# A change to a kernel

A Trainium2 kernel in raw Bass. Each change is traced through the code before it is run; then its result is given, and at the end why.

## The inputs

From the reference program:

~~~python
D_MODEL = 1024
BATCH = 1
SEQ = 128
DEPTH = 1
DEC_BATCH = 1
DEC_SEQ = 1024
PAST_LEN = 128
GRID_W = 64
EPS = 1e-6
NEG_INF = -1e30
NA_HEADS = 6
NA_DIM = 64
NA_WIDTH = NA_HEADS * NA_DIM
NA_ROWS = 8
NA_COLS = 16
NA_QBLOCK = 16
NA_KBLOCK = 32
RPB_ROWS = 2 * NA_ROWS - 1
RPB_COLS = 2 * NA_COLS - 1
CTX_QBLOCK = 128
ML_HEADS = 4
ML_DIM = 96
ML_WIDTH = ML_HEADS * ML_DIM
ML_CHUNK = 64
ML_FORGET_BIAS = 3.0
POOL_WINDOWS = (2, 4, 8, 16)
POOL_GROUPS = 4
POOL_DIM = 64
POOL_WIDTH = POOL_GROUPS * POOL_DIM
MIX_WIDTH = NA_WIDTH + ML_WIDTH + POOL_WIDTH
N_GATE_COLS = 4 * ML_HEADS
IN_COLS = 3 * NA_WIDTH + 4 * ML_WIDTH + N_GATE_COLS + POOL_WIDTH
N_EXPERTS = 16
N_EXPERT_GROUPS = 4
EXPERTS_PER_GROUP = N_EXPERTS // N_EXPERT_GROUPS
TOP_K = 2
D_EXPERT = 512
ADA_DIM = 6 * D_MODEL
kernel_name = 'hybrid_na_mlstm_pool_moe_diffusion_step'
~~~

The reference program's inputs, by name, type and shape:

~~~text
x_prompt: float32 [1, 128, 1024]
x_sample: float32 [1, 1024, 1024]
cache_k_attn: float32 [1, 1, 128, 6, 64]
cache_v_attn: float32 [1, 1, 128, 6, 64]
state_mlstm_C: float32 [1, 1, 2, 4, 96, 96]
state_mlstm_n: float32 [1, 1, 2, 4, 96]
state_mlstm_m: float32 [1, 1, 2, 4]
c: float32 [1, 1024]
c_ctx: float32 [1024]
w_ada: float32 [1, 1024, 6144]
b_ada: float32 [1, 6144]
norm1: float32 [1, 1024]
w_in: float32 [1, 1024, 2960]
b_in: float32 [1, 2960]
rpb: float32 [1, 6, 15, 31]
ml_norm: float32 [1, 384]
w_pool: float32 [1, 4, 64, 64]
pool_scale: float32 [1, 256]
w_out: float32 [1, 1024, 1024]
norm2: float32 [1, 1024]
w_router: float32 [1024, 16]
b_router: float32 [16]
w_gate: float32 [1, 16, 1024, 512]
w_up: float32 [1, 16, 1024, 512]
w_down: float32 [1, 16, 512, 1024]
final_norm: float32 [1024]
~~~

## The kernel

This version passes the check below. Parts that the changes do not touch are left out, as marked.

~~~python
from contextlib import ExitStack
import numpy as np
import concourse.bass as bass
from concourse import mybir
F32 = mybir.dt.float32
U32 = mybir.dt.uint32
I32 = mybir.dt.int32
ALU = mybir.AluOpType
ACT = mybir.ActivationFunctionType
AX = mybir.AxisListType
P = 128
D = 1024
KD = D // P
LAT, CTX = 1024, 128
TOK = LAT + CTX
NT = TOK // P
# ... lines 17 to 19 left out
BANK = 512
SB_COLUMNS = 52992
HEADS, HD = 6, 64
AW = HEADS * HD
GRID_W, ROWS = 64, 16
KROWS, KCOLS = 8, 16
EDGE_SLOTS = 14
INNER_ROWS = 10
TAB_SLOTS = EDGE_SLOTS + INNER_ROWS
RPB_R, RPB_C = 15, 31
PADW = 2 * GRID_W - 1
MH, MD = 4, 96
MW = MH * MD
MA = MD + 1
# ... lines 34 to 37 left out
C_QA, C_KA, C_VA = 0, AW, 2 * AW
C_QB = 3 * AW
C_KB, C_VB, C_OB, C_TAIL = C_QB + MW, C_QB + 2 * MW, C_QB + 3 * MW, C_QB + 4 * MW
TAIL = N_GATES + PW
NE, EG, EPG, DF = 16, 4, 4, 512
# ... lines 43 to 54 left out
        self.engine, self.sem, self.n = engine, sem, 0
    def add(self, instruction):
        instruction.then_inc(self.sem, 1)
        self.n = self.n + 1
        return instruction
    def settle(self):
        self.engine.wait_ge(self.sem, self.n)
    def link(self, instruction):
        self.add(instruction)
        self.settle()
class Arena:
    def __init__(self, tensor, columns):
        self.tensor, self.columns, self.at, self.high = tensor, columns, 0, 0
    def take(self, shape, rows=P):
        n = int(np.prod(shape))
        a = self.tensor[0:rows, self.at:self.at + n]
        self.at += n
        self.high = max(self.high, self.at)
        assert self.at <= self.columns, (self.at, self.columns)
        if len(shape) == 2:
            a = a.rearrange("p (a b) -> p a b", a=shape[0])
        if len(shape) == 3:
            a = a.rearrange("p (a b c) -> p a b c", a=shape[0], b=shape[1])
        return a
def bc(ap, shape):
    return ap.to_broadcast(list(shape))
def program(nc, x_all, cache_k, cache_v, state_C, state_n, state_m, c_both, w_ada, b_ada, norm1, w_in, b_in,
# ... lines 82 to 85 left out
    with ctx, nc.allow_non_contiguous_dma(reason="biases, states and modulation inputs as columns"):
        sb = ctx.enter_context(nc.sbuf_tensor("sb", [P, SB_COLUMNS], F32))
        ps = ctx.enter_context(nc.psum_tensor("ps", [P, 8 * BANK], F32))
        ar = Arena(sb, SB_COLUMNS)
        def sem(name):
            return ctx.enter_context(nc.semaphore(name))
        def bank(n, cols=BANK, at=0):
            return ps[:, n * BANK + at:n * BANK + at + cols]
        mod_rows = nc.dram_tensor("mod_rows", [2, 6 * D], F32, kind="Internal").ap()
        rpb_rows = nc.dram_tensor("rpb_rows", [HEADS * RPB_R, GRID_W, PADW], F32, kind="Internal").ap()
# ... lines 96 to 98 left out
        ident = ar.take([P])
        gate = [ar.take([NT]) for _ in range(2)]
# ... lines 101 to 104 left out
        ss2, ln2, y2, t2 = (ar.take([NT]) for _ in range(4))
# ... lines 106 to 112 left out
        og = sb[:, ar.columns:ar.columns + NT * MW].rearrange("p (t n) -> p t n", t=NT)
        start_h = ar.at
        ar.take([KD, TOK])
        mark_h = ar.at
        x_res = ar.take([NT, D])
# ... lines 118 to 128 left out
        ada_loaded = [sem(f"ada_loaded{s}") for s in range(2)]
# ... lines 130 to 133 left out
        x_loaded = sem("x_loaded")
# ... lines 135 to 162 left out
        with nc.Block() as block:
            @block.sync
            def _(sp):
                for v in range(2):
                    sp.dma_start(cc[:, v, :], c_both[v].rearrange("(k p) -> p k", p=P)).then_inc(c_ready, 16)
                sp.dma_start(brow[0:2], bass.AP(b_ada.tensor, 0, [[0, 2], [1, 6 * D]])).then_inc(c_ready, 16)
                for v, n in enumerate((norm1, norm2)):
                    sp.dma_start(nrow[0:2, v], bass.AP(n.tensor, 0, [[0, 2], [1, D]])).then_inc(c_ready, 16)
# ... lines 171 to 176 left out
            def _(act):
                st = Steps(act, act_mod)
# ... lines 179 to 187 stand in the diff
                    st.add(nc.scalar.activation(sq_junk, x_res[:, t, :], ACT.Square, accum_out=ss[:, t:t + 1]))
                st.settle()
# ... lines 190 to 192 left out
                nc.scalar.activation(y0, lnv, ACT.Exp, scale=-0.5).then_inc(guess_ready, 1)
# ... lines 194 to 214 left out
        def mod_row(part):
            return bass.AP(mod_rows.tensor, part * D, [[0, P], [6 * D, 2], [1, D]])
# ... lines 217 to 221 left out
        def norm_stage(tag, x, rinv, rows_of, nat, outT, sp_more=None, pe_more=None, dve_more=None, dve_last=None, pool_more=None, pe_first=None, dve_first=None, rows=None):
# ... lines 223 to 230 left out
            nat_ready, turned, copied, dve_s = (sem(tag + n) for n in ("nat_ready", "turned", "copied", "dve"))
            nat_of = lambda t: two[t % 2] if ring else nat[:, t, :]
            with nc.Block() as block:
# ... lines 234 to 271 left out
                def _(pe):
                    if pe_first:
                        pe_first(pe)
                    for t in range(NT):
                        pe.wait_ge(nat_ready, t + 1)
                        if t >= 2:
                            pe.wait_ge(copied, t - 1)
# ... lines 279 to 283 left out
                        if pe_more:
                            pe_more(pe, t, copied)
            ar.at = mark
        hT = sb[:, start_h:mark_h].rearrange("p (k t) -> p k t", k=KD)
        FROM = EARLY_BLOCKS + AHEAD
        def rest_sp(sp):
# ... lines 290 to 295 stand in the diff
        def first_pe(pe):
# ... lines 297 to 306 left out
                read_ada(dve, FROM + t - 1)
# ... lines 308 to 313 stand in the diff
        qbT, kbT = ar.take([MH, TOK]), ar.take([MH, TOK])
        vb = ar.take([NT, MH, MA])
        gi, gf = ar.take([NT, 64]), ar.take([NT, 64])
        after_mlstm_in = ar.at
        qaT, kaT = ar.take([HEADS, TOK]), ar.take([3, TOK])
# ... lines 319 to 321 left out
        after_proj = ar.at
        wring = [ar.take([KD, AW]) for _ in range(2)]
        zero_tile = ar.take([D])
        mln = ar.take([MW])
# ... lines 326 to 332 stand in the diff
            if kind == "T":
                m = P if c0 < C_VA else MD
                for b in range(n // m):
                    units += [(g, b, m, t0, tn) for t0, tn in ((0, 512), (512, 512), (1024, 128))]
# ... lines 337 to 343 stand in the diff
        with nc.Block() as block:
            @block.sync
            def _(sp):
                src = w_in.rearrange("(k p) n -> p k n", p=P)
                sp.dma_start(mln, bass.AP(ml_norm.tensor, 0, [[0, P], [1, MW]])).then_inc(bias_loaded, 16)
                sp.dma_start(bias_a, b_in[0:2 * AW].rearrange("(b p) -> p b", p=P)).then_inc(bias_loaded, 16)
                sp.dma_start(bias_b[0:MD], b_in[C_QB:C_QB + 2 * MW].rearrange("(b p) -> p b", p=MD)).then_inc(bias_loaded, 16)
                for c0, at in ofs.items():
# ... lines 352 to 358 stand in the diff
            def _(pe):
                seen = set()
                for i, (g, b, m, t0, tn) in enumerate(units):
                    if g not in seen:
                        seen.add(g)
# ... lines 364 to 370 stand in the diff
                                                    hT[:, k, t0:t0 + tn], start=(k == 0), stop=(k == KD - 1))
                        else:
                            last = nc.tensor.matmul(bank(i % 8)[:, 0:m], hT[:, k, t0:t0 + P], w[:, k, 0:m],
                                                    start=(k == 0), stop=(k == KD - 1))
                    last.then_inc(proj_mm, 1)
            @block.gpsimd
            def _(pool):
# ... lines 378 to 384 left out
                with pool.Fori(MIN_TILES, N_SLOT_TILES) as j:
                    pool.dma_start(slot_y[bass.ds(j * P, P), :], zero_tile).then_inc(slots_zeroed, 16)
# ... lines 387 to 393 stand in the diff
                st = Steps(dve, dve_proj)
                dve.wait_ge(bias_loaded, 16 * 7)
                dve.wait_ge(sig_in, 4)
                for i, (g, b, m, t0, tn) in enumerate(units):
# ... lines 398 to 400 left out
                    if groups[g][0] == "T":
                        if c0 < C_VA:
                            dst, bias = (qaT if c0 == C_QA else kaT), bias_a[:, (c0 // P) + b:(c0 // P) + b + 1]
                            scale = HD ** -0.5 if c0 == C_QA else 1.0
                        else:
                            col = (0 if c0 == C_QB else MH) + b
                            dst, bias = (qbT if c0 == C_QB else kbT), bias_b[0:MD, col:col + 1]
                            scale = float(MD) ** -0.5 if c0 == C_QB else 1.0
# ... lines 409 to 415 left out
                    else:
# ... lines 417 to 424 left out
                        else:
                            for dst, at in ((gi, 0), (gf, MH)):
                                for way in range(2):
                                    c = at + 2 * MH * way
                                    st.add(nc.vector.tensor_tensor(dst[:, b, 32 * way:32 * way + MH], p[:, c:c + MH],
# ... lines 430 to 438 stand in the diff
                        st.link(nc.vector.tensor_tensor(o, o, mln, ALU.mult))
        ar.at = start_h
        mix = ar.take([NT, D])
        ar.at = after_proj
        mark = ar.at
        band = ar.take([PG * 6, P])
# ... lines 445 to 450 stand in the diff
                return [(t, 3)]
# ... lines 452 to 457 left out
        with nc.Block() as block:
            @block.sync
            def _(sp):
# ... lines 461 to 466 stand in the diff
                for t in range(NT + 1):
# ... lines 468 to 494 left out
            def _(dve):
                for t in range(NT):
                    dve.wait_ge(pool_y, t + 1)
# ... lines 498 to 511 stand in the diff
        for h in range(HEADS):
            for t in range(NT):
                if t == CTX_TILE:
                    att.append((h, t, None, 0, 0))
                elif 2 * t in LOCALS:
# ... lines 517 to 543 stand in the diff
                        stored[0] += 16
            @block.gpsimd
            def _(pool):
                pool.wait_ge(att_in, 48)
                for h in range(HEADS):
                    pool.wait_ge(tab_in[h % 2], 64 * (h // 2 + 1))
                    nc.gpsimd.tensor_tensor(tab[h % 2], tab[h % 2], winmask, ALU.add).then_inc(tab_ready, 1)
# ... lines 551 to 555 left out
            def _(pe):
                pe.wait_ge(att_in, 48)
# ... lines 558 to 672 left out
        ar.at = after_mlstm_in
        cols = ar.take([NT, 4, 64])
        decay = ar.take([8, NT])
        selm = ar.take([8, P])
        r1 = ar.take([TOK])
        keep = ar.at
        ar_top = Arena(sb, ar.columns)
        ar_top.at = ar.columns - 8 * TOK - NT * MW
        ar.columns = ar_top.at
        giT, gfT, bT, mT, reset, w1, w2 = (ar.take([TOK]) for _ in range(7))
        sw = ar_top.take([8, NT, P])
        knat = ar_top.take([NT, MW])
        kq_mm, kq_cp, kn_turned, kn_cp = sem("kq_mm"), sem("kq_copied"), sem("k_turned"), sem("k_copied")
# ... lines 686 to 697 stand in the diff
                    sp.dma_start(m0[32 * way:32 * way + MH], state_m[way, :, None]).then_inc(g_in, 16)
                sp.wait_ge(ml_gates, 8)
                sp.dma_start(out_m[0, :, None], mT[0:MH, TOK - 1:TOK]).then_inc(out_stored, 16)
# ... lines 701 to 737 left out
            def _(act):
# ... lines 739 to 746 left out
                for t in range(NT):
                    act.wait_ge(kn_turned, t + 1)
                    nc.scalar.activation(knat[:, t, :], bank(3 + 4 * (t % 2))[:, 0:MW], ACT.Copy).then_inc(kn_cp, 1)
                act.wait_ge(a_rdy, 1)
                nc.scalar.activation(w1[0:64], w1[0:64], ACT.Exp).then_inc(e_rdy, 1)
                nc.scalar.activation(w2[0:64], w2[0:64], ACT.Exp).then_inc(e_rdy, 1)
                nc.scalar.activation(gfT[0:64], mT[0:64], ACT.Exp, scale=-1.0).then_inc(e_rdy, 1)
            @block.vector
# ... lines 755 to 760 stand in the diff
                dve.wait_ge(g_copied, 2)
# ... lines 762 to 764 left out
                dve.wait_ge(g_in, 64)
                st.add(nc.vector.tensor_tensor_scan(bT[FW], reset[FW], gfT[FW], 0.0, ALU.mult, ALU.add))
                st.add(nc.vector.tensor_tensor_scan(bT[BW][:, ::-1], reset[BW][:, ::-1], gfT[BW][:, ::-1], 0.0, ALU.mult, ALU.add))
                for seg, init in ((slice(0, LAT), True), (slice(LAT, TOK), False)):
                    for rows, way in ((FW, 0), (BW, 1)):
                        o, a, b = (x[rows, seg] for x in (mT, gfT, giT))
                        if way:
# ... lines 772 to 777 stand in the diff
                v3 = lambda x, rows: x[rows].rearrange("p (c t) -> p c t", c=NT)
# ... lines 779 to 793 left out
                st.add(nc.vector.tensor_copy(cols, ps[:, 0:NT * 256].rearrange("p (t n r) -> p t n r", t=NT, n=4)))
                dve.wait_ge(dec_mm, 1)
# ... lines 796 to 801 stand in the diff
        sm_in, am_rdy, bc_mm, ew_add, ew_exp, sw_rdy = (sem(n) for n in (
            "scanmask_in", "a_masked", "weights_mm", "weights_added", "weights_exp", "sw_ready"))
        row_order = [MH * way + h for h in range(MH) for way in (1, 0)]
        def a_col(t, way, h0=0, n=1):
            return cols[:, t, 0, 32 * way + h0:32 * way + h0 + n]
        with nc.Block() as block:
# ... lines 808 to 813 stand in the diff
                for n, r in enumerate(row_order):
                    way, h = divmod(r, MH)
                    if n >= 2:
                        pool.wait_ge(ew_add, n - 1)
                    nc.gpsimd.tensor_tensor(am[n % 2], bc(scanmask[:, way:way + 1, :], (P, NT, P)),
                                            bc(cols[:, :, 0, 32 * way + h:32 * way + h + 1], (P, NT, P)), ALU.add).then_inc(am_rdy, 1)
            @block.tensor
            def _(pe):
                for n, r in enumerate(row_order):
                    if n >= 2:
# ... lines 824 to 830 stand in the diff
                for n in range(8):
                    act.wait_ge(ew_add, n + 1)
                    nc.scalar.activation(ew[n % 2], ew[n % 2], ACT.Exp).then_inc(ew_exp, 1)
            @block.vector
            def _(dve):
                def add(n):
                    dve.wait_ge(bc_mm, n + 1)
                    dve.wait_ge(am_rdy, n + 1)
                    if n >= 2:
                        dve.wait_ge(sw_rdy, n - 1)
                    src = ps[:, 4 * (n % 2) * BANK:4 * (n % 2) * BANK + TOK].rearrange("p (c t) -> p c t", c=NT)
                    nc.vector.tensor_tensor(ew[n % 2], src, am[n % 2], ALU.add).then_inc(ew_add, 1)
                add(0)
                for n, r in enumerate(row_order):
# ... lines 845 to 847 left out
                    if n:
# ... lines 849 to 855 stand in the diff
        dn = ar.take([MH])
# ... lines 857 to 865 stand in the diff
            order += [(c, 0), (7 - c, 1)]
        hb = mix[:, :, AW:AW + MW]
        def whole_after(t):
            return 1 + max(i for i, (u, _) in enumerate(order) if u == t)
# ... lines 870 to 878 stand in the diff
                    sp.dma_start(out_n[way].rearrange("h d -> d h"), cctx[0:MD, MH * way:MH * way + MH, MD]).then_inc(out_stored, 16)
# ... lines 880 to 882 left out
            def _(pool):
                for i, (t, way) in enumerate(order):
                    if i >= KW_RING:
                        pool.wait_ge(sc_mm, i - KW_RING + 1)
                    nc.gpsimd.tensor_tensor(kw[i % KW_RING].rearrange("p (h d) -> p h d", h=MH),
                                            knat[:, t, :].rearrange("p (h d) -> p h d", h=MH),
                                            bc(cols[:, t, 3, 32 * way:32 * way + MH][:, :, None], (P, MH, MD)), ALU.mult).then_inc(kw_rdy, 1)
            @block.tensor
            def _(pe):
                pe.wait_ge(c_in, 64)
                for i, (t, way) in enumerate(order):
                    pe.wait_ge(kw_rdy, i + 1)
# ... lines 895 to 917 left out
            def _(dve):
# ... lines 919 to 921 left out
                for i, (t, way) in enumerate(order):
                    b = 3 * (i % 2)
                    hs = slice(MH * way, MH * way + MH)
# ... lines 925 to 940 left out
                    if first:
                        nc.vector.tensor_tensor(dst, num[:, :, 0:MD], bc(dn[:, :, None], (P, MH, MD)), ALU.mult).then_inc(sc_used, 1)
                    else:
                        st.link(nc.vector.tensor_tensor(num[:, :, 0:MD], num[:, :, 0:MD], bc(dn[:, :, None], (P, MH, MD)), ALU.mult))
                        nc.vector.tensor_tensor(dst, dst, num[:, :, 0:MD], ALU.add).then_inc(sc_used, 1)
                dve.wait_ge(sc_used, len(order))
                dve.wait_ge(hb_sq, 1)
                nc.vector.tensor_scalar(ssb, ssb, 1.0 / MD, EPS, ALU.mult, ALU.add).then_inc(hb_mean, 1)
                dve.wait_ge(hb_guess, 1)
# ... lines 950 to 952 left out
        ar.at = mark_h
        ar.columns = SB_COLUMNS - NT * MW
        x1 = ar.take([NT, D])
        h2 = ar.take([NT, D])
# ... lines 957 to 968 stand in the diff
        sq2, mean2, guess2 = sem("n2_squares"), sem("n2_mean"), sem("n2_guess")
# ... lines 970 to 978 stand in the diff
                    sp.dma_start(x1[:, t, :], x_all[t * P:(t + 1) * P, :]).then_inc(ox_in, 16)
                load_rows_of(n2_rows, (3, 4), sp, n2_rows_in)
            @block.tensor
            def _(pe):
# ... lines 983 to 991 left out
                for t in range(NT):
# ... lines 993 to 997 left out
                    for half in range(2):
# ... lines 999 to 1005 stand in the diff
            def _(act):
# ... lines 1007 to 1028 left out
            def _(dve):
                st = Steps(dve, dve_o)
                def norm_gate(t):
                    h4 = hb[:, t, :].rearrange("p (h d) -> p h d", h=MH)
                    st.link(nc.vector.tensor_tensor(h4, h4, bc(ysb[:, MH * t:MH * t + MH][:, :, None], (P, MH, MD)), ALU.mult))
                    nc.vector.tensor_tensor(hb[:, t, :], hb[:, t, :], og[:, t, :], ALU.mult).then_inc(mix_rdy, 1)
# ... lines 1035 to 1038 left out
                for t in range(NT):
# ... lines 1040 to 1042 left out
                    for half in range(2):
                        hs = slice(half * BANK, (half + 1) * BANK)
                        st.link(nc.vector.tensor_tensor(h2[:, t, hs], bank(4 + 2 * (t % 2) + half), g1[:, side(t), hs], ALU.mult))
                        nc.vector.tensor_tensor(x1[:, t, hs], x1[:, t, hs], h2[:, t, hs], ALU.add).then_inc(o_add, 1)
                dve.wait_ge(sq2, 1)
                nc.vector.tensor_scalar(ss2, ss2, 1.0 / D, EPS, ALU.mult, ALU.add).then_inc(mean2, 1)
                dve.wait_ge(guess2, 1)
                newton(st, y2, t2, ss2)
# ... lines 1051 to 1056 stand in the diff
        half_cols = 3 * KD * DF
        halves = sb[:, moe_w:moe_w + 2 * half_cols].rearrange("p (s n) -> p s n", s=2)
# ... lines 1059 to 1068 left out
        def router_sp(sp):
            sp.dma_start(wr, w_router.rearrange("(k p) n -> p k n", p=P)).then_inc(wr_in, 16)
            load_gate_up(sp, w_even, 0, 0)
            load_down(sp, w_even, 0, 0)
            sp.dma_start(w_odd[:, half_cols - 8:half_cols - 4], k_ident[:, 0:4]).then_inc(gu_ld[1], 16)
            sp.dma_start(w_odd[:, half_cols - 4:half_cols], k_ident[:, 0:4]).then_inc(d_ld[1], 16)
# ... lines 1075 to 1094 stand in the diff
        brr, cids, tok_f, tok_ids = ar.take([NE]), ar.take([CHUNKS]), ar.take([NT]), ar.take([NT]).bitcast(I32)
        NEt = NT * NE
        lg, sco, sel, cmpb = ar.take([NEt]), ar.take([NEt]), ar.take([NEt]), ar.take([NEt * EPG])
        rank, oh1, oh2, tmp, both, sl = (ar.take([NEt]) for _ in range(6))
# ... lines 1099 to 1103 left out
        s12, rden = ar.take([3, NT]), ar.take([NT])
# ... lines 1105 to 1108 left out
        r_in, r_exp, both_rdy, pos_mm, slot_rdy, scattered, dve_r = (sem(n) for n in (
            "router_in", "router_exp", "picked", "position_mm", "slot_ready", "scattered", "dve_router"))
        with nc.Block() as block:
            @block.sync
            def _(sp):
                sp.dma_start(upper, k_upper).then_inc(r_in, 16)
                sp.dma_start(brr, bass.AP(b_router.tensor, 0, [[0, P], [1, NE]])).then_inc(r_in, 16)
                sp.dma_start(cids, bass.AP(k_chunk_ids.tensor, 0, [[0, P], [1, CHUNKS]])).then_inc(r_in, 16)
                sp.dma_start(tok_f, k_token_ids).then_inc(r_in, 16)
            @block.tensor
            def _(pe):
                pe.wait_ge(r_in, 64)
                pe.wait_ge(both_rdy, 1)
                nc.tensor.matmul(bank(1)[:, 0:NEt], upper, both, start=True, stop=True)
                nc.tensor.matmul(bank(3)[:, 0:NEt], ones, both, start=True, stop=True).then_inc(pos_mm, 1)
# ... lines 1124 to 1130 stand in the diff
                for t in range(NT):
                    for n in range(2):
# ... lines 1133 to 1138 stand in the diff
                v = nc.vector
                st.add(v.memset(ones, 1.0))
# ... lines 1141 to 1144 left out
                dve.wait_ge(r_exp, 1)
# ... lines 1146 to 1167 left out
                for oh in (oh1, oh2):
                    o4 = oh.rearrange("p (n e) -> p n e", e=EPG)
# ... lines 1170 to 1182 stand in the diff
                    st.link(v.tensor_tensor(base_[:, t, :], base_[:, t - 1, :], tot[:, t - 1, :], ALU.add))
                st.link(v.tensor_tensor(cnt, base_[:, NT - 1, :], tot[:, NT - 1, :], ALU.add))
# ... lines 1185 to 1191 left out
                st.link(v.tensor_tensor(s3, base_, bc(off[:, None, :], (P, NT, NE)), ALU.add))
                st.link(v.tensor_tensor(sl, sl, bank(1)[:, 0:NEt], ALU.add))
                st.add(v.tensor_copy(tok_ids, tok_f))
                for n, oh in enumerate((oh1, oh2)):
                    st.link(v.tensor_tensor(tmp, sl, oh, ALU.mult))
# ... lines 1197 to 1202 stand in the diff
                dve.wait_ge(slot_rdy, 1)
                st.link(v.tensor_tensor_scan(cumch, ones[:, 0:NE], nch, 0.0, ALU.mult, ALU.add))
# ... lines 1205 to 1227 left out
        ar.at = after_x1 - NT * D
        ar.at = start_h
# ... lines 1230 to 1235 left out
        ar.at = mark_h + NT * D
        g2 = ar.take([2, D])
        fn = ar.take([D])
        f_in = sem("final_in")
# ... lines 1240 to 1254 left out
                    engine.nop()
            return used
# ... lines 1257 to 1267 stand in the diff
                        done = sp.value_load(last_chunk[0:1, bass.ds(e - 2, 1)], min_val=0, max_val=MAX_CHUNKS)
                        sp.wait_ge(gu_mm, 4 * done + 1)
# ... lines 1270 to 1273 left out
            def _(pool):
                def load_ids(i, tile):
                    for s in range(2):
                        pool.dma_start(row_ids[:, s:s + 1], slot_token[bass.ds((tile + s) * P, P), :]).then_inc(ids_ld, 16)
                    pool.wait_ge(ids_ld, 32 * i + 32)
                def load_rows():
                    for s in range(2):
                        pool.indirect_dma_start(xs[s], None, h2_rows, bass.IndirectOffsetOnAxis(row_ids[:, s:s + 1].bitcast(U32), 0)).then_inc(x_ld, 16)
                def store_y(n, tile):
                    for s in range(2):
                        pool.wait_ge(y_rdy[s], n)
                        pool.dma_start(slot_y[bass.ds((tile + s) * P, P), :], yo[s]).then_inc(y_st[s], 16)
# ... lines 1286 to 1409 left out
                    def link(ins, n):
                        ins.then_inc(g_dve, 1)
                        dve.wait_ge(g_dve, 3 * j + n)
# ... lines 1413 to 1435 left out
        ar.at = after_x1
# ... lines 1437 to 1447 left out
        with nc.Block() as block:
# ... lines 1449 to 1483 left out
            def _(dve):
# ... lines 1485 to 1496 left out
                def finish(n):
# ... lines 1498 to 1500 left out
                    for t in range(BATCH * n, BATCH * (n + 1)):
                        if t >= 2:
                            dve.wait_ge(y_stored[t % 2], 16 * (t // 2))
                        v.scalar_tensor_tensor(out=z[t % 2], in0=x1[:, t, :], scalar=fs[:, 2, t:t + 1], in1=fn, op0=ALU.mult, op1=ALU.mult).then_inc(z_out, 1)
                dve.wait_ge(f_in, 32)
# ... lines 1506 to 1515 left out
def constants():
# ... lines 1517 to 1523 stand in the diff
    s, t = np.arange(P)[:, None], np.arange(P)[None, :]
    scanmask = np.stack([np.where(s <= t, 0, NEG), np.where(s >= t, 0, NEG)]).astype(f)
    reset = np.ones((64, TOK), f)
# ... lines 1527 to 1532 left out
    winmask = np.tile(window[None, :, None, :], (2, 1, TAB_SLOTS, 1))
# ... lines 1534 to 1536 left out
    winmask = winmask.reshape(P, TAB_SLOTS, GRID_W)
# ... lines 1538 to 1580 left out
~~~

## The check

Each version is built for the chip and then run in the instruction-level simulator with its race detector on. The run must end, and the outputs must be finite and agree with the reference within bounds. A version can fail by a data race, a semaphore race, a deadlock, NaN or inf, wrong values, a read of memory that it has not written, or a refusal by the build. The simulator fills memory that was never written with NaN and refuses most reads of bytes that still belong to an earlier tile.

## Change 1, to the kernel above

~~~diff
--- before.py
+++ after.py
@@ -179,9 +179,11 @@
                 act.dma_start(ident, k_ident).then_inc(const_ready, 16)
                 act.wait_ge(c_ready, 16 * 5)
                 nc.scalar.activation(ce, cc, ACT.Exp, scale=-1.0).then_inc(silu_exp, 1)
-                act.wait_ge(ada_loaded[0], 16)
-                act.dma_start(x_res, x_all.rearrange("(t p) d -> p t d", p=P)).then_inc(x_loaded, 16)
-                act.wait_ge(x_loaded, 16)
+                for n in range(3):
+                    act.wait_ge(ada_loaded[n % 2], 16 * (n // 2 + 1))
+                    for t in range(3 * n, 3 * n + 3):
+                        act.dma_start(x_res[:, t, :], x_all[t * P:(t + 1) * P, :]).then_inc(x_loaded, 16)
+                act.wait_ge(x_loaded, 16 * NT)
                 for t in range(NT):
                     if t:
                         st.settle()
@@ -290,6 +292,7 @@
             for n in range(FROM, MOD_BLOCKS):
                 load_ada(sp, n)
             sp.dma_start(rpb_rows, bass.AP(rpb_pad.tensor, 0, [[PADW, HEADS * RPB_R], [0, GRID_W], [1, PADW]])).then_inc(mod_stored, 16)
+            sp.dma_start(w_first, w_in.rearrange("(k p) n -> p k n", p=P)[:, :, C_QA:C_QA + AW]).then_inc(w_loaded[0], 16)
             sp.wait_ge(mod_ready, 2)
             sp.dma_start(mod_rows[:, 2 * D:6 * D], mrow[0:2, 2 * D:6 * D]).then_inc(mod_stored, 16)
             sp.wait_ge(mod_stored, 48)
@@ -308,6 +311,8 @@
         def rest_scale(dve):
             dve.wait_ge(mod_evac, MOD_BLOCKS)
             scale_ada(4, 1)
+        w_first = sb[:, ar.columns:ar.columns + KD * AW].rearrange("p (k n) -> p k n", k=KD)
+        w_loaded = [sem(f"w_loaded{s}") for s in range(2)]
         norm_stage("n1_", x_res, y0, (0, 1), None, hT, rest_sp, rest_pe, rest_dve, rest_scale,
                    pe_first=first_pe, dve_first=first_dve)
         ar.at = mark_h
@@ -326,7 +331,7 @@
         bias_a, bias_b = ar.take([6]), ar.take([8])
         bias_row = ar.take([3 * MW + TAIL])
         ofs = {C_VA: 0, C_VB: MW, C_OB: 2 * MW, C_TAIL: 3 * MW}
-        groups = [("N", C_OB, MW), ("T", C_QA, AW), ("T", C_KA, AW), ("N", C_VA, AW), ("T", C_QB, MW), ("T", C_KB, MW),
+        groups = [("T", C_QA, AW), ("N", C_OB, MW), ("T", C_KA, AW), ("N", C_VA, AW), ("T", C_QB, MW), ("T", C_KB, MW),
                   ("N", C_VB, MW), ("N", C_TAIL, TAIL)]
         units = []
         for g, (kind, c0, n) in enumerate(groups):
@@ -337,7 +342,6 @@
             else:
                 units += [(g, t, n, t * P, P) for t in range(NT)]
         last_of = {g: max(i for i, u in enumerate(units) if u[0] == g) for g in range(len(groups))}
-        w_loaded = [sem(f"w_loaded{s}") for s in range(2)]
         bias_loaded = sem("bias_loaded")
         proj_mm, proj_evac = sem("proj_mm"), sem("proj_evac")
         dve_proj, sig_exp, sig_in = sem("dve_proj"), sem("sig_exp"), sem("sig_in")
@@ -352,7 +356,9 @@
                     n = TAIL if c0 == C_TAIL else MW
                     sp.dma_start(bias_row[:, at:at + n], bass.AP(b_in.tensor, c0, [[0, P], [1, n]])).then_inc(bias_loaded, 16)
                 for g, (_, c0, n) in enumerate(groups):
-                    if g >= 2:
+                    if g == 0:
+                        continue
+                    if g >= 3:
                         sp.wait_ge(proj_mm, last_of[g - 2] + 1)
                     sp.dma_start(wring[g % 2][:, :, 0:n], src[:, :, c0:c0 + n]).then_inc(w_loaded[g % 2], 16)
             @block.tensor
@@ -364,7 +370,7 @@
                         pe.wait_ge(w_loaded[g % 2], 16 * (g // 2 + 1))
                     if i >= 8:
                         pe.wait_ge(proj_evac, i - 7)
-                    w = wring[g % 2]
+                    w = wring[g % 2] if g else w_first
                     for k in range(KD):
                         if groups[g][0] == "T":
                             last = nc.tensor.matmul(bank(i % 8)[0:m, 0:tn], w[:, k, b * m:(b + 1) * m],
@@ -387,7 +393,7 @@
                 pool.wait_ge(slots_zeroed, 16 * (1 + N_SLOT_TILES - MIN_TILES))
             @block.scalar
             def _(act):
-                act.wait_ge(proj_evac, last_of[0] + 1)
+                act.wait_ge(proj_evac, last_of[1] + 1)
                 nc.scalar.activation(og, og, ACT.Exp, scale=-1.0).then_inc(sig_exp, 1)
             @block.vector
             def _(dve):
@@ -430,9 +436,9 @@
                                                                    row[:, c:c + MH], ALU.add))
                             ins = nc.vector.tensor_tensor(pin[:, b, :], p[:, N_GATES:TAIL], row[:, N_GATES:TAIL], ALU.add)
                     ins.then_inc(proj_evac, 1)
-                    if last_of[0] < i <= last_of[0] + NT:
-                        o = og[:, i - last_of[0] - 1, :]
-                        if i == last_of[0] + 1:
+                    if last_of[1] < i <= last_of[1] + NT:
+                        o = og[:, i - last_of[1] - 1, :]
+                        if i == last_of[1] + 1:
                             dve.wait_ge(sig_exp, 1)
                         st.link(nc.vector.tensor_scalar(o, o, 1.0, None, ALU.add))
                         st.link(nc.vector.reciprocal(o, o))
@@ -445,6 +451,19 @@
         wp = ar.take([PG, PD])
         ps_row = ar.take([PW])
         pT = [ar.take([PG, P]) for _ in range(2)]
+        att_low = ar.at
+        ck, ckT, cv = ar.take([AW]), ar.take([3, P]), ar.take([AW])
+        kc_nat = ar.take([AW])
+        winmask = ar.take([TAB_SLOTS, GRID_W])
+        tab = [ar.take([TAB_SLOTS, GRID_W])]
+        att_high = ar.at
+        att_in, tab_in = sem("att_in"), [sem("tab_in0"), sem("tab_in1")]
+        def load_table(sp, h):
+            for half in range(2):
+                for s0, n, dr in ((0, EDGE_SLOTS, 1 - half), (EDGE_SLOTS, INNER_ROWS, 3 - half)):
+                    src = bass.AP(rpb_rows.tensor, (h * RPB_R + dr) * GRID_W * PADW + GRID_W - 1,
+                                  [[PADW - 1, GRID_W], [GRID_W * PADW, n], [1, GRID_W]])
+                    sp.dma_start(tab[h % 2][GRID_W * half:GRID_W * (half + 1), s0:s0 + n, :], src).then_inc(tab_in[h % 2], 16)
         pool_in, pool_mm, pool_cp, pool_y, pool_out = (sem("pool_in"), sem("pool_mm"), sem("pool_cp"), sem("pool_y"), sem("pool_out"))
         def band_terms(t):
             if t == CTX_TILE:
@@ -461,6 +480,10 @@
                 sp.dma_start(band, k_band).then_inc(pool_in, 16)
                 sp.dma_start(wp[0:PD], w_pool.rearrange("g c e -> c g e")).then_inc(pool_in, 16)
                 sp.dma_start(ps_row, bass.AP(pool_scale.tensor, 0, [[0, P], [1, PW]])).then_inc(pool_in, 16)
+                sp.dma_start(ck, cache_k).then_inc(att_in, 16)
+                sp.dma_start(cv, cache_v).then_inc(att_in, 16)
+                sp.dma_start(winmask, k_winmask).then_inc(att_in, 16)
+                load_table(sp, 0)
             @block.tensor
             def _(pe):
                 pe.wait_ge(pool_in, 48)
@@ -498,14 +521,14 @@
                     nc.vector.tensor_tensor(mix[:, t, AW + MW:D], bank(2 + t % 2)[:, 0:PW], ps_row, ALU.mult).then_inc(pool_out, 1)
         ar.at = mark
         ar.at = after_attention_in
-        ck, ckT, cv = ar.take([AW]), ar.take([3, P]), ar.take([AW])
-        kc_nat = ar.take([AW])
-        winmask = ar.take([TAB_SLOTS, GRID_W])
-        tab = [ar.take([TAB_SLOTS, GRID_W]) for _ in range(2)]
         SW_ = INNER_ROWS * GRID_W + P
         sc = [ar.take([SW_]) for _ in range(2)]
+        ar.at = after_proj
+        tab += [ar.take([TAB_SLOTS, GRID_W])]
         pr = [ar.take([SW_]) for _ in range(2)]
         pt = [ar.take([SW_ // P, P]) for _ in range(2)]
+        assert ar.at <= att_low
+        ar.at = att_high
         stat = ar.take([HEADS * NT, 4])
         LOCALS = {0: (0, 8, 6), 2: (0, 8, 4), 12: (8, 8, 2), 14: (8, 8, 0)}
         att = []
@@ -517,27 +540,20 @@
                     att.append((h, t) + LOCALS[2 * t])
                 else:
                     att.append((h, t, 2 * t - 4, INNER_ROWS, EDGE_SLOTS))
-        att_in, ck_turned, ck_ready, tab_in, tab_ready = (sem("att_in"), sem("ck_turned"), sem("ck_ready"), [sem("tab_in0"), sem("tab_in1")], sem("tab_ready"))
+        ck_turned, ck_ready, tab_ready = sem("ck_turned"), sem("ck_ready"), sem("tab_ready")
         s_mm, s_read, negmax, probs, p_turned, p_cp_act, p_cp_dve, pv_mm, att_out = (sem(n) for n in (
             "score_mm", "score_read", "negmax", "probs", "probs_turned", "pt_copied_act", "pt_copied_dve", "pv_mm", "att_out"))
         dve_att = sem("dve_att")
         with nc.Block() as block:
             @block.sync
             def _(sp):
-                sp.dma_start(ck, cache_k).then_inc(att_in, 16)
-                sp.dma_start(cv, cache_v).then_inc(att_in, 16)
-                sp.dma_start(winmask, k_winmask).then_inc(att_in, 16)
                 sp.dma_start(out_v, va[:, CTX_TILE, :]).then_inc(out_stored, 16)
                 stored[0] += 16
                 for h in range(HEADS):
                     if h >= 2:
                         sp.wait_ge(s_read, NT * (h - 1))
-                    for half in range(2):
-                        for s0, n, dr in ((0, EDGE_SLOTS, 1 - half), (EDGE_SLOTS, INNER_ROWS, 3 - half)):
-                            src = bass.AP(rpb_rows.tensor, (h * RPB_R + dr) * GRID_W * PADW + GRID_W - 1,
-                                          [[PADW - 1, GRID_W], [GRID_W * PADW, n], [1, GRID_W]])
-                            sp.dma_start(tab[h % 2][GRID_W * half:GRID_W * (half + 1), s0:s0 + n, :],
-                                         src).then_inc(tab_in[h % 2], 16)
+                    if h:
+                        load_table(sp, h)
                     if h == 1:
                         sp.wait_ge(ck_ready, 2)
                         sp.dma_start(out_k, kc_nat).then_inc(out_stored, 16)
@@ -686,12 +702,12 @@
         m0, min_, r1e, ewe = ar.take([1]), ar.take([NT]), ar.take([NT]), ar.take([NT])
         g_in, g_turned, g_copied, f_abs, f_exp, a_rdy, e_rdy, ew_turned, dec_mm, ml_gates = (sem(n) for n in (
             "gate_in", "gate_turned", "gate_copied", "f_abs", "f_softplus", "exps_in", "exps_ready", "cols_turned", "decay_mm", "dve_gates"))
-        act_g = sem("act_gates")
+        act_g, r1_zeroed = sem("act_gates"), sem("r1_zeroed")
         FW, BW = slice(0, 32), slice(32, 64)
         with nc.Block() as block:
             @block.sync
             def _(sp):
-                sp.dma_start(selm[0:64], k_sel).then_inc(g_in, 16)
+                sp.dma_start(selm, k_sel).then_inc(g_in, 16)
                 sp.dma_start(reset[0:64], k_reset).then_inc(g_in, 16)
                 sp.wait_ge(ml_gates, 1)
                 for way in range(2):
@@ -755,6 +771,7 @@
             def _(dve):
                 st = Steps(dve, ml_gates)
                 st.add(nc.vector.memset(m0[0:64], 0.0))
+                nc.vector.memset(r1, 0.0).then_inc(r1_zeroed, 1)
                 dve.wait_ge(g_turned, 1)
                 nc.vector.tensor_copy(giT[0:64], ps[0:64, 0:TOK]).then_inc(g_copied, 1)
                 nc.vector.tensor_copy(gfT[0:64], ps[0:64, 4 * BANK:4 * BANK + TOK]).then_inc(g_copied, 1)
@@ -772,6 +789,7 @@
                             o, a, b = (x[:, ::-1] for x in (o, a, b))
                         st.add(nc.vector.tensor_tensor_scan(o, a, b, m0[rows, 0:1] if init else 0.0, ALU.add, ALU.max))
                 st.settle()
+                dve.wait_ge(r1_zeroed, 1)
                 st.add(nc.vector.tensor_tensor(r1[0:64], bT[0:64], mT[0:64], ALU.subtract))
                 st.add(nc.vector.memset(min_[0:64], 0.0))
                 st.link(nc.vector.tensor_tensor(giT[0:64], giT[0:64], bT[0:64], ALU.subtract))
@@ -796,6 +814,8 @@
                 st.add(nc.vector.tensor_copy(decay, bank(6)[:, 0:8 * NT].rearrange("p (r t) -> p r t", r=8)))
         ar.at = keep
         keep_s = ar.at
+        cs = ar.take([8, MA])
+        c_in = sem("state_in")
         scanmask = ar.take([2, P])
         am = [ar.take([NT, P]) for _ in range(2)]
         ew = [ar.take([NT, P]) for _ in range(2)]
@@ -808,6 +828,9 @@
             @block.sync
             def _(sp):
                 sp.dma_start(scanmask, k_scanmask).then_inc(sm_in, 16)
+                for way in range(2):
+                    sp.dma_start(cs[0:MD, MH * way:MH * way + MH, 0:MD], state_C[way].rearrange("h d e -> d h e")).then_inc(c_in, 16)
+                    sp.dma_start(cs[0:MD, MH * way:MH * way + MH, MD], state_n[way].rearrange("h d -> d h")).then_inc(c_in, 16)
             @block.gpsimd
             def _(pool):
                 pool.wait_ge(sm_in, 16)
@@ -824,7 +847,7 @@
                         pe.wait_ge(ew_add, n - 1)
                     for t0, tn in ((0, 512), (512, 512), (1024, 128)):
                         at = 4 * (n % 2) * BANK + t0
-                        last = nc.tensor.matmul(ps[:, at:at + tn], selm[0:64, r, :], r1[0:64, t0:t0 + tn], start=True, stop=True)
+                        last = nc.tensor.matmul(ps[:, at:at + tn], selm[:, r, :], r1[:, t0:t0 + tn], start=True, stop=True)
                     last.then_inc(bc_mm, 1)
             @block.scalar
             def _(act):
@@ -849,7 +872,7 @@
                         dve.wait_ge(sw_rdy, n)
                     nc.vector.tensor_tensor(sw[:, r], ew[n % 2], sw[:, r % MH], ALU.mult).then_inc(sw_rdy, 1)
         ar.at = keep_s
-        cs = ar.take([8, MA])
+        ar.at += 8 * MA
         cctx = ar.take([8, MA])
         hn = [ar.take([MH, MA]) for _ in range(2)]
         ct = ar.take([MH, MA])
@@ -857,9 +880,14 @@
         KW_RING = 4
         kw = [ar.take([MW]) for _ in range(KW_RING)]
         sq = ar.take([MD])
+        wo_at = max(ar.at + NT * MH * 3, mark_h + 2 * NT * D + 4 * D)
+        assert wo_at + KD * BANK <= ar.columns
+        wo = [sb[:, wo_at + n * KD * BANK:wo_at + (n + 1) * KD * BANK].rearrange("p (k n) -> p k n", k=KD) for n in range(2)]
+        wo_src = w_out.rearrange("(k p) n -> p k n", p=P)
+        wo_in = [sem("wo_in0"), sem("wo_in1")]
         ssb, lnb, tb = (ar.take([NT * MH]) for _ in range(3))
-        c_in, sc_mm, sc_used, c_new, hb_mean, hb_guess, hb_sq, c_ctx_rdy, kw_rdy = (sem(n) for n in (
-            "state_in", "scan_mm", "scan_used", "state_new", "hb_mean", "hb_guess", "hb_squares", "ctx_state_ready", "keys_weighted"))
+        sc_mm, sc_used, c_new, hb_mean, hb_guess, hb_sq, c_ctx_rdy, kw_rdy = (sem(n) for n in (
+            "scan_mm", "scan_used", "state_new", "hb_mean", "hb_guess", "hb_squares", "ctx_state_ready", "keys_weighted"))
         dve_scan, act_scan = sem("dve_scan"), sem("act_scan")
         order = [(CTX_TILE, 0), (CTX_TILE, 1)]
         for c in range(8):
@@ -870,9 +898,7 @@
         with nc.Block() as block:
             @block.sync
             def _(sp):
-                for way in range(2):
-                    sp.dma_start(cs[0:MD, MH * way:MH * way + MH, 0:MD], state_C[way].rearrange("h d e -> d h e")).then_inc(c_in, 16)
-                    sp.dma_start(cs[0:MD, MH * way:MH * way + MH, MD], state_n[way].rearrange("h d -> d h")).then_inc(c_in, 16)
+                sp.dma_start(wo[0], wo_src[:, :, 0:BANK]).then_inc(wo_in[0], 16)
                 sp.wait_ge(c_ctx_rdy, 2)
                 for way in range(2):
                     sp.dma_start(out_C[way].rearrange("h d e -> d h e"), cctx[0:MD, MH * way:MH * way + MH, 0:MD]).then_inc(out_stored, 16)
@@ -957,12 +983,11 @@
         after_x1 = ar.at
         n2_rows = (ar.take([2, D]), ar.take([2, D]))
         after_rows = ar.at
-        wo = ar.take([KD, D])
+        ar.at = wo_at + 2 * KD * BANK
         g1 = ar.take([2, D])
         mt = [ar.take([KD, P]) for _ in range(2)]
         o_in, ox_in, o_turned, o_cp, o_mm, o_add = (sem(n) for n in ("g1_in", "ox_in", "mix_turned", "mix_copied", "out_mm", "out_add"))
         mix_rdy = sem("mix_ready")
-        wo_in = [sem("wo_in0"), sem("wo_in1")]
         dve_o, act_o = sem("dve_out"), sem("act_out")
         sq_junk = ar.take([D])
         n2_rows_in = sem("n2_rows_in")
@@ -970,9 +995,7 @@
         with nc.Block() as block:
             @block.sync
             def _(sp):
-                for half in range(2):
-                    hs = slice(half * BANK, (half + 1) * BANK)
-                    sp.dma_start(wo[:, :, hs], w_out.rearrange("(k p) n -> p k n", p=P)[:, :, hs]).then_inc(wo_in[half], 16)
+                sp.dma_start(wo[1], wo_src[:, :, BANK:2 * BANK]).then_inc(wo_in[1], 16)
                 sp.dma_start(g1, mod_row(2)).then_inc(o_in, 16)
                 sp.wait_ge(wo_in[1], 16)
                 for t in range(NT):
@@ -999,7 +1022,7 @@
                         if t == 0:
                             pe.wait_ge(wo_in[half], 16)
                         for k in range(KD):
-                            last = nc.tensor.matmul(bank(4 + 2 * (t % 2) + half), mt[t % 2][:, k, :], wo[:, k, half * BANK:(half + 1) * BANK],
+                            last = nc.tensor.matmul(bank(4 + 2 * (t % 2) + half), mt[t % 2][:, k, :], wo[half][:, k, :],
                                                     start=(k == 0), stop=(k == KD - 1))
                     last.then_inc(o_mm, 1)
             @block.scalar
@@ -1051,6 +1074,12 @@
         ar.at = after_rows
         h2T = mix.rearrange("p t d -> p (t d)").rearrange("p (k t) -> p k t", k=KD)
         wr = ar.take([KD, NE])
+        lgT = ar.take([TOK])
+        lgT_mm, lgT_cp = sem("logits_mm"), sem("logits_copied")
+        def router_dve(dve):
+            for n, (t0, t1) in enumerate(((0, 4), (4, 8), (8, 9))):
+                dve.wait_ge(lgT_mm, n + 1)
+                nc.vector.tensor_copy(lgT[0:NE, t0 * P:t1 * P], bank((2, 3, 6)[n])[0:NE, 0:(t1 - t0) * P]).then_inc(lgT_cp, 1)
         router_mark = ar.at
         wr_in, r_mm, moe_w = sem("router_weights_in"), sem("router_mm"), SB_COLUMNS - 2 * 3 * KD * DF
         assert moe_w + 3 * KD * DF >= ar.at + 4 * D
@@ -1075,20 +1104,25 @@
         def router_pe(pe, t, copied):
             if t == 0:
                 pe.wait_ge(wr_in, 16)
-            for u in ([t - 1] if t else []) + ([t] if t == NT - 1 else []):
-                pe.wait_ge(copied, u + 1)
-                for k in range(KD):
-                    last = nc.tensor.matmul(bank(2)[:, u * NE:(u + 1) * NE], h2T[:, k, u * P:(u + 1) * P], wr[:, k, :],
-                                            start=(k == 0), stop=(k == KD - 1))
+            for t0, t1 in ((0, 4), (4, 8), (8, 9)):
+                if t == min(t1, NT - 1):
+                    pe.wait_ge(copied, t1)
+                    n = (t1 - t0) * P
+                    for k in range(KD):
+                        last = nc.tensor.matmul(bank((2, 3, 6)[t0 // 4])[0:NE, 0:n], wr[:, k, :],
+                                                h2T[:, k, t0 * P:t1 * P], start=(k == 0), stop=(k == KD - 1))
+                    last.then_inc(lgT_mm, 1)
             if t == NT - 1:
+                pe.wait_ge(lgT_cp, 3)
+                for u in range(NT):
+                    last = nc.tensor.transpose(bank(7)[:, u * NE:(u + 1) * NE], lgT[0:NE, u * P:(u + 1) * P], ident[0:NE, 0:NE])
                 last.then_inc(r_mm, 1)
         h2_stored = sem("h2_stored")
         def store_h2(pool, nat_ready):
             for t in range(NT):
                 pool.wait_ge(nat_ready, t + 1)
                 pool.dma_start(h2_rows[t * P:(t + 1) * P, :], h2[:, t, :]).then_inc(h2_stored, 16)
-            pool.wait_ge(h2_stored, 16 * NT)
-        norm_stage("n2_", x1, y2, (3, 4), h2, h2T, router_sp, router_pe, pool_more=store_h2,
+        norm_stage("n2_", x1, y2, (3, 4), h2, h2T, router_sp, router_pe, dve_last=router_dve, pool_more=store_h2,
                    rows=(n2_rows, n2_rows_in))
         ar.at = router_mark
         upper, ones = ar.take([P]), ar.take([P])
@@ -1124,7 +1158,7 @@
             @block.scalar
             def _(act):
                 act.wait_ge(r_mm, 1)
-                nc.scalar.activation(lg, bank(2)[:, 0:NEt], ACT.Exp, scale=-1.0).then_inc(r_exp, 1)
+                nc.scalar.activation(lg, bank(7)[:, 0:NEt], ACT.Exp, scale=-1.0).then_inc(r_exp, 1)
             @block.gpsimd
             def _(pool):
                 pool.wait_ge(slot_rdy, 1)
@@ -1133,6 +1167,7 @@
                         pool.indirect_dma_start(slot_token, bass.IndirectOffsetOnAxis(slot[n].bitcast(U32)[:, t:t + 1], 0),
                                                 tok_ids[:, t:t + 1], None).then_inc(scattered, 16)
                 pool.wait_ge(scattered, 16 * 2 * NT)
+                pool.wait_ge(h2_stored, 16 * NT)
             @block.vector
             def _(dve):
                 st = Steps(dve, dve_r)
@@ -1170,13 +1205,6 @@
                     st.add(v.tensor_tensor(o4, o4, g4, ALU.mult))
                 st.settle()
                 v.tensor_tensor(both, oh1, oh2, ALU.add).then_inc(both_rdy, 1)
-                for n, oh in enumerate((oh1, oh2)):
-                    st.link(v.tensor_tensor(tmp, sco, oh, ALU.mult))
-                    st.link(v.tensor_reduce(s12[:, n, :], tmp.rearrange("p (t e) -> p t e", t=NT), AX.X, ALU.add))
-                st.link(v.tensor_tensor(rden, s12[:, 0, :], s12[:, 1, :], ALU.add))
-                st.link(v.reciprocal(rden, rden))
-                for n in range(2):
-                    st.add(v.tensor_tensor(gate[n], s12[:, n, :], rden, ALU.mult))
                 dve.wait_ge(pos_mm, 1)
                 st.link(v.tensor_copy(tot, bank(3)[:, 0:NEt].rearrange("p (t e) -> p t e", t=NT)))
                 for t in range(1, NT):
@@ -1197,6 +1225,13 @@
                     st.link(v.tensor_reduce(s12[:, 2, :], tmp.rearrange("p (t e) -> p t e", t=NT), AX.X, ALU.add))
                     st.link(v.tensor_copy(slot[n].bitcast(U32), s12[:, 2, :]))
                 nc.vector.memset(ones[:, 0:1], 1.0).then_inc(slot_rdy, 1)
+                for n, oh in enumerate((oh1, oh2)):
+                    st.link(v.tensor_tensor(tmp, sco, oh, ALU.mult))
+                    st.link(v.tensor_reduce(s12[:, n, :], tmp.rearrange("p (t e) -> p t e", t=NT), AX.X, ALU.add))
+                st.link(v.tensor_tensor(rden, s12[:, 0, :], s12[:, 1, :], ALU.add))
+                st.link(v.reciprocal(rden, rden))
+                for n in range(2):
+                    st.add(v.tensor_tensor(gate[n], s12[:, n, :], rden, ALU.mult))
                 st.link(v.tensor_scalar(nch, cnt, 0.0, None, ALU.is_gt))
                 for k in range(1, (TOK + CHUNK - 1) // CHUNK):
                     st.link(v.scalar_tensor_tensor(out=nch, in0=cnt, scalar=float(CHUNK * k), in1=nch, op0=ALU.is_gt, op1=ALU.add))
@@ -1257,11 +1292,11 @@
         with nc.Block() as block:
             @block.sync
             def _(sp):
-                sp.dma_start(g2, mod_row(5)).then_inc(f_in, 16)
-                sp.dma_start(fn, bass.AP(final_norm.tensor, 0, [[0, P], [1, D]])).then_inc(f_in, 16)
                 sp.wait_ge(x_turned, 1)
                 load_gate_up(sp, w_odd, 1, 1)
                 load_down(sp, w_odd, 1, 1)
+                sp.dma_start(g2, mod_row(5)).then_inc(f_in, 16)
+                sp.dma_start(fn, bass.AP(final_norm.tensor, 0, [[0, P], [1, D]])).then_inc(f_in, 16)
                 with sp.Fori(1, NE // 2) as i:
                     for s, dst in enumerate((w_even, w_odd)):
                         e = 2 * i + s
@@ -1517,7 +1552,7 @@
     f = np.float32
     ident = np.eye(P, dtype=f)
     upper = np.triu(np.ones((P, P), f), 1)
-    sel = np.zeros((64, 8, P), f)
+    sel = np.zeros((P, 8, P), f)
     for way in range(2):
         for h in range(MH):
             sel[32 * way + h, MH * way + h, :] = 1
~~~

### Trace

1. The diff, in order.
 - Activation queue: `x_res` loaded as 9 tile DMAs, paced by `ada_loaded`; one wait at 144 on `x_loaded`.
 - `rest_sp`: new DMA into `w_first`, incrementing `w_loaded[0]`. `w_first` is 3072 columns at `ar.columns`, the place of `og`.
 - Projection: groups 0 and 1 swap; `w_loaded` moves earlier; the SP loop skips g=0 and gates only g>=3; PE picks `w_first` for g=0; the `og` passes key on `last_of[1]`.
 - Pool block: attention tiles and the first table loaded early; the attention layout is rebuilt.
 - Gates: `selm` and `r1` use all 128 rows, with `r1_zeroed`.
 - Weights block: `cs` loaded early, with `c_in`.
 - Scan: `wo[0]` loaded early; `wo` becomes two halves.
 - Router: logits computed transposed through banks 2, 3, 6, then 7; the `h2_stored` wait moves; the gate arithmetic moves.
 - Expert block: `g2` and `fn` loads moved later. `k_sel` gets 128 rows.

2. `x_res` pacing. n=0 waits `ada_loaded[0]`>=16, n=1 waits `ada_loaded[1]`>=16, n=2 waits `ada_loaded[0]`>=32. The third wait needs ada block 2, which SP loads in its own stream. `act.wait_ge(x_loaded, 16 * NT)` is 144, the sum of all nine DMAs, so no partial sum is trusted. This closes on the printed lines; the `load_ada` gating is left out.

3. Who owns `w_first`? It covers the first 3072 of the 3456 columns of `og`, above `ar.columns`, where `take` cannot reach. DVE writes `og` when it evacuates group 1. Those matmuls follow all nine group 0 units on PE, and the Trainium skill's TensorE page states that matmuls complete in program order. DVE's evacuation of a group 1 unit therefore comes after PE's last read of `w_first`. The closures in `rest_sp` resolve because `w_first` and `w_loaded` are bound before `norm_stage` is called.

4. Counts on `w_loaded`. Groups by slot: even 0, 2, 4, 6 on `w_loaded[0]`; odd 1, 3, 5, 7 on `w_loaded[1]`. PE waits `16 * (g // 2 + 1)`: g=0 16, g=1 16, g=2 32, g=3 32. The totals match: `w_first` supplies the first 16 of slot 0. Buffers also hold: g=2 is the first user of `wring[0]`, g=3 waits for group 1, g=4 waits for group 2.

5. Can anything other than `w_first` meet PE's wait at 16 for g=0? SP in the projection block issues bias loads, skips g=0, issues g=1 on `w_loaded[1]`, and then g=2 with `if g >= 3: sp.wait_ge(proj_mm, ...)` not applying. The g=2 DMA therefore carries +16 on `w_loaded[0]` with no wait before it. Before the change g=2 waited for `last_of[0] + 1`, which implied that PE had already passed its wait at 16.

6. Is `w_first` known to have landed before g=2 is issued? After its `dma_start`, `rest_sp` waits on `mod_ready`>=2 and `mod_stored`>=48. Neither counts `w_first`; `mod_stored` sums the two mod row stores and `rpb_rows`. No printed wait on `w_loaded[0]` exists between the two issues. Ending a Block lines up engines; the change itself treats an SP DMA as outliving a block (`wo_in[0]` is waited on one block later).

7. Does the shared SP queue order them? The Trainium skill's DMA page says completion is not FIFO per issuing engine, and that two DMAs in flight on one semaphore can fill a wait with the later one's early increments. With `w_first` at 10 of 16 and g=2 at 6, `w_loaded[0]` reads 16 and PE starts group 0 on incomplete weights. The wait at 16 can be met by different increments. This is a fault in the code, though it depends on timing for wrong data.

8. Projection order otherwise. `act` waits `proj_evac`>=18 and runs Exp on `og`. Group 2 is KA with 3 blocks times 3 spans = 9 units, i=18..26, so `o = og[:, i - 18, :]` covers tiles 0..8. DVE's `proj_evac` increment for i=17 precedes its `sig_exp` wait, so no cycle forms.

9. Attention layout. Pool tiles up to `att_low`: band 3072, `wp` 256, `ps_row` 256, `pT` 1024, a sum of 4608. Reused from `after_proj`: tab 1536, `pr` 1536, `pt` 1536, also 4608. The assert holds with equality. `tab[0]` and `ck`, `cv`, `winmask` sit above and survive. `tab_in[0]` reaches 64 from the early load; h=2 waits `s_read` 9, so its increments are gated. `att_in` is waited only at its full 48.

10. Zero rows. `memset(r1, 0.0)` fills 128 rows; the subtract into `r1[0:64]` follows `dve.wait_ge(r1_zeroed, 1)`. `selm` takes all of `k_sel`, now 128 rows. The K=128 matmul reads only written, finite bytes.

11. `cs` sits at `keep_s`, 776 columns inside the dead `giT`; the scan block skips the same 776 columns, and `c_in`>=64 is the full count of four DMAs. `wo[0]` starts past the three `ssb` tiles and is asserted below `ar.columns`, where `sw` begins. `wo[1]` is written in the next block, after `sw` is dead.

12. Router. t=4 computes tokens 0..511 after `copied`>=4; t=8 computes the other two after 8 and 9. Outputs are 16 rows by 512, one bank each. DVE copies the three into `lgT`, PE waits `lgT_cp`>=3, and nine transposes fill 144 columns of bank 7. `dve_last` placement and the norm's own banks are in omitted lines. `tmp` and `s12` reuse is serialised by `st.link`. The moved `h2_stored` wait still precedes the expert block's gathers.

13. Weighing. Space, counts, bank reads and zero rows close. What stays open is step 5 to 7: two unordered DMAs on `w_loaded[0]` against a PE wait at 16. It is met at the first projection unit and does not depend on hidden values, and a detector of semaphore races should report it there. The data race that follows from it is secondary. The forecast is a semaphore race.

Verdict before the run: it fails with a semaphore race (chance of passing: 17 in 100).

### Result

The version failed with a semaphore race.

~~~text
SemaphoreRace: SP (I-500) increments semaphore 119:w_loaded0 from 16 to 32 and is not ordered after PE (I-514)'s wait for it >= 16, which can be met by SP (I-213) (incremented it to 16) and also by this update: on hardware the wait may pass after either.
~~~

## Trying a fix

Steps 5 to 7 found it: PE (I-514)'s wait on `w_loaded0` for 16 is meant for `w_first` (SP I-213), but group 2's load (SP I-500, 16 to 32) is unordered. SP must see 16 first; that keeps both early loads and every later count.

~~~diff
--- before.py
+++ after.py
@@ -359,4 +359,6 @@
                     if g == 0:
                         continue
+                    if g == 2:
+                        sp.wait_ge(w_loaded[0], 16)
                     if g >= 3:
                         sp.wait_ge(proj_mm, last_of[g - 2] + 1)
~~~

Group 2's increment now follows all 16 increments that PE's first wait counts, so it cannot stand in for one of them. The new wait cannot deadlock: `w_first` was issued one block earlier and group 1 is issued before the wait. No count or space changes. The remaining risk is a second fault further on, in the early attention, state or output weight loads or in the router, partly in left-out lines. Chance of passing: 80 in 100.

The patched version passed the check.

The pass confirms that ordering group 2's load behind all 16 increments of `w_first` removes the race. The patch cures it without adding order beyond that; it was not run on a chip. It gives up the overlap of `w_first` with group 2's load. The later loads already wait for more: group 3's waits until PE has finished group 1. The old gate, `if g >= 2` on `proj_mm`, would order it too, but holds the load until PE has finished group 0.

## Why change 1 failed

The rule that decides the case is that of a wait for at least a count: an increment that the wait did not count is safe when it is ordered after the wait, or after the increments that the wait counted. Before the change, `if g >= 2: sp.wait_ge(proj_mm, last_of[g - 2] + 1)` gave the first order. The patch gives the second.

A chip could be harmed: the Trainium skill's DMA page reports stale data when two DMAs in flight share a semaphore. Here it needs `w_first` still in flight after the norm stage, which no printed wait excludes. Not run.

The trace in hindsight. The forecast was right. Step 5 decided it, with step 7 adding the hardware mechanism. Step 4 recounts correctly but tests only totals and buffer reuse, not which increment can meet each wait.

Step 12 is false in "Outputs are 16 rows by 512": the third output, from (8, 9), is 16 by 128, since `n = (t1 - t0) * P`.

Steps 2 and 12 leave ada gating, `dve_last` placement and the norm's banks to omitted lines; the patched version's pass settles those for the simulator only. Step 6 rests on printed waits alone. Step 13's "data race that follows" is not in the message; the patched version does not have its cause.

To carry over. When a first load moves into an earlier block but keeps a ring slot's semaphore, check that the slot's next increment is still ordered behind the consumer's first wait, or behind the increments that this wait counts. Here freeing the slot's buffer removed the gate that had also ordered the count.
